# A change to a kernel

A Trainium2 kernel in raw Bass. Each change is traced through the code before it is run; then its result is given, and at the end why.

## The inputs

From the reference program:

~~~python
D_MODEL = 1024
BATCH = 1
SEQ = 512
DEPTH = 2
N_MIXERS = 2
HEAD_DIM = 64
ATTN_HEADS = D_MODEL // HEAD_DIM
ATTN_WIDTH = ATTN_HEADS * HEAD_DIM
DILATED_GROUPS = ((128, 1), (512, 4), (2048, 16))
N_GROUPS_A = len(DILATED_GROUPS)
ATTN_IN_COLS = 3 * N_GROUPS_A * ATTN_WIDTH + ATTN_WIDTH
REL_BUCKETS = 32
REL_MAX_DIST = 2048
SSM_WIDTH = D_MODEL
SSM_GROUP = 16
SSM_N_GROUPS = SSM_WIDTH // SSM_GROUP
SSM_STATE = 64
N_ATTN_LAYERS = (DEPTH + 1) // 2
N_SSM_LAYERS = DEPTH // 2
EPS = 1e-6
NEG = -1e30
DEPTH_2 = 4
N_MIXERS_2 = 3
N_A = (DEPTH_2 + 2) // N_MIXERS_2
N_B = (DEPTH_2 + 1) // N_MIXERS_2
N_C = DEPTH_2 // N_MIXERS_2
DA_HEADS = 8
DA_HEAD_DIM = 64
DA_QK = 2 * DA_HEADS * DA_HEAD_DIM
DA_V = DA_HEADS * 2 * DA_HEAD_DIM
HG_EXPAND = 128
HG_HEADS = D_MODEL // HG_EXPAND
HG_KDIM = HG_EXPAND
HG_VDIM = D_MODEL // HG_HEADS
HG_FDIM = HG_HEADS * HG_KDIM
HG_CHUNK = 64
SW_Q_HEADS = 16
SW_KV_HEADS = 2
SW_HEAD_DIM = 64
SW_GROUP = SW_Q_HEADS // SW_KV_HEADS
def setup_inputs(seed=0):
    out = dict(first_inputs(seed))
    for name, value in second_inputs(seed + 1).items():
        if name != "x":
            out[name + "_2"] = value
    return out
def setup_inputs(seed=0):
    import zlib
    import numpy as np
    out = dict(_drawn_inputs(seed))
    spreads = {}
    factors = {'ssm_a_re': 8.0,
     'ssm_b_glu': 8.0,
     'hg_lower_bound_2': 8.0,
     'da_subln_2': 8.0,
     'hg_gnorm_2': 8.0,
     'sw_sinks_2': 8.0}
    for name, (base, spread) in spreads.items():
        noise = np.random.default_rng([zlib.crc32(name.encode()), seed]).standard_normal(out[name].shape)
        drawn = base * np.exp(spread * noise) if base else spread * noise
        out[name] = jnp.asarray(drawn.astype(out[name].dtype))
    for name, factor in factors.items():
        out[name] = (out[name] * factor).astype(out[name].dtype)
    return out
~~~

## The kernel

This version passes the check below. Parts that the changes do not touch are left out, as marked.

~~~python
import math
from contextlib import ExitStack
import numpy as np
import concourse.bass as bass
from concourse import mybir
F32 = mybir.dt.float32
F32R = mybir.dt.float32r
I32 = mybir.dt.int32
ALU = mybir.AluOpType
ACT = mybir.ActivationFunctionType
AX = mybir.AxisListType
STAGES = ("attn", "ssm", "layer0", "layer1", "layer2", "layer3")
P = 128
S = 512
D = 1024
TT = S // P
KT = D // P
# ... lines 18 to 28 left out
SSM_N = S // SSM_T
# ... lines 30 to 32 left out
SW_ORDER = [h for j in range(4) for h in (2 * j, 2 * j + 1, 8 + 2 * j, 9 + 2 * j)]
def f_chunks(w):
    n = w.shape[1] // 256
    return w.reshape(KT, P, n, 256).transpose(2, 1, 0, 3).reshape(n, P, CHUNK)
def t_chunks(w):
    k, n = w.shape
    return w.reshape(k // 512, 4, P, n // 512, 512).transpose(3, 0, 2, 1, 4).reshape(-1, P, CHUNK)
def attn_chunks(w):
# ... lines 41 to 56 stand in the diff
    out = []
    for i in range(4):
        a, b = 2 * i, 2 * i + 1
        out.append(f_chunks(np.concatenate([q[:, a], k[:, a], q[:, b], k[:, b], v[:, a], v[:, b]], axis=1)))
    return np.concatenate(out)
def sw_chunks(w):
    q, k, v = w[:, :1024].reshape(D, 16, 64), w[:, 1024:1152], w[:, 1152:]
    cols = [k[:, :64], k[:, :64], k[:, 64:], k[:, 64:], v, v, q[:, SW_ORDER].reshape(D, 1024)]
    return f_chunks(np.concatenate(cols, axis=1))
def layer_rest_chunks(wo, up, down, gate, ple):
    parts = [t_chunks(wo)]
    for q in range(4):
        parts += [f_chunks(up[:, 1024 * q:1024 * (q + 1)]), t_chunks(down[1024 * q:1024 * (q + 1)])]
    parts += [t_chunks(gate), ple.reshape(2, P, D).transpose(1, 0, 2).reshape(1, P, CHUNK)]
    return np.concatenate(parts)
def pack_weights(i):
    g = lambda n: np.asarray(i[n])
# ... lines 74 to 76 left out
    if "ssm" in STAGES:
        parts += [f_chunks(g("ssm_w_in")[0]), f_chunks(g("ssm_w_glu")[0]), t_chunks(g("ssm_w_out")[0])]
    for layer in range(N_LAYERS):
        if f"layer{layer}" not in STAGES:
            continue
        kind, j = layer % 3, layer // 3
        if kind == 0:
            parts.append(da_chunks(g("da_w_in_2")[j]))
            wo = g("da_w_out_2")[j]
        elif kind == 1:
            w = g("hg_w_in_2")[j]
            parts += [f_chunks(w[:, :2048]), t_chunks(w[:, 2048:])]
# ... lines 89 to 108 left out
W1, W2 = 256, 128
L1, L2 = W1 + P - 1, W2 + P - 1
LA = L1 + 2 * L2
WD, WS = 512, 256
# ... lines 113 to 120 left out
    return np.concatenate(a, axis=1), np.concatenate(b, axis=1)
def hg_masks():
    m = np.zeros((P, HG_LEVELS + 1, P), np.int32)
    for lev in range(HG_LEVELS):
        c = P >> (lev + 1)
        for s in range(P):
            if (s // c) % 2 == 0:
                t0 = (s // c + 1) * c
# ... lines 129 to 137 left out
    def __init__(self, handle, base=0):
        self.h, self.base = handle, base
# ... lines 140 to 147 left out
        self.before, self.per, self.k0 = self.start + self.k, per, self.k
# ... lines 149 to 154 left out
def build(nc, t, out):
    ctx = ExitStack()
    with ctx:
        taken = {}
        def sb(name, shape, dt=F32, c=ctx):
            taken[name] = taken.get(name, 0) + 1
            return c.enter_context(nc.sbuf_tensor(name if taken[name] == 1 else f"{name}_{taken[name]}", shape, dt))
        def signal(name, base=0):
            s = Signal(ctx.enter_context(nc.semaphore(name)), base)
            if base:
                credited.append(s)
            return s
# ... lines 167 to 171 left out
        Y = sb("Y", [P, TT, D])
        YF = Y[:, :, :].rearrange("p a b -> p (a b)").rearrange("p (k s) -> p k s", k=KT)
# ... lines 174 to 176 left out
        ident = sb("ident", [P, P])
# ... lines 178 to 181 left out
        PS = [ctx.enter_context(nc.psum_tensor(f"bank{i}", [P, 512], F32)) for i in range(8)]
# ... lines 183 to 185 left out
        w_used = signal("w_used", CREDIT)
# ... lines 187 to 211 left out
        def load_chunk(sp, c, slot):
            sp.wait_ge(w_split.h, c - RAW + 1)
            sp.dma_start(raw[slot][:, :], t["weights"][bass.ds(c, 1)].rearrange("a p n -> p (a n)")).then_inc(raw_in[slot].h, 16)
# ... lines 215 to 220 left out
        def stream(eng, first, last, unit, one):
            last = min(last, NCH)
            n = (last - first) // unit
            if n >= 2:
                with eng.Fori(0, n) as i:
                    for j in range(unit):
                        one(i * unit + (first + j), first + j)
                first += n * unit
            for c in range(first, last):
                one(c, c)
# ... lines 231 to 238 left out
        def three(psum, hi_pairs, first, last):
            (sh, sl), (mh, ml) = hi_pairs
            nc.tensor.matmul(psum, sh, mh, start=first, stop=False)
            nc.tensor.matmul(psum, sl, mh, start=False, stop=False)
            return nc.tensor.matmul(psum, sh, ml, start=False, stop=last)
        def f_tile(psum, slot, m, xh=XTh, xl=XTl):
            for k in range(KT):
                c = slice(256 * k + P * m, 256 * k + P * m + P)
                last = three(psum, ((wh[slot][:, c], wl[slot][:, c]), (xh[:, k, :], xl[:, k, :])), k == 0, k == KT - 1)
            return last
        def v_tile(psum, slot, c0, n, tok):
            for k in range(KT):
                c = slice(256 * k + c0, 256 * k + c0 + n)
                last = three(psum, ((tok(XTh, k), tok(XTl, k)), (wh[slot][:, c], wl[slot][:, c])), k == 0, k == KT - 1)
            return last
        def t_tile(psum, slot, kks, xs, tok, first, last, width=512, c0=0, step=512):
            xh, xl = xs
            for n, (kk, k) in enumerate(kks):
                c = slice(step * kk + c0, step * kk + c0 + width)
                r = three(psum, ((tok(xh, k), tok(xl, k)), (wh[slot][:, c], wl[slot][:, c])),
                          first and n == 0, last and n == len(kks) - 1)
            return r
# ... lines 261 to 266 stand in the diff
            eng.wait_ge(bias_ds_stored.h, 16 * 2)
        def wait_bias_a_stored(eng):
            eng.wait_ge(bias_a_stored.h, 16 * 3)
        def setup(a_scope, b_scope):
            with ExitStack() as c:
# ... lines 272 to 276 left out
                made = signal("made")
                tables = signal("tables")
                with nc.Block() as block:
# ... lines 280 to 286 left out
                    def _(pool):
# ... lines 288 to 290 left out
                        link(pool.memset(ident[:, :], 0.0))
                        pool.memset(rb[32:33, :], 1.0).then_inc(made.h, 1)
                        pool.wait_ge(made.h, 1)
                        pool.affine_select(out=ident[:, :], in_=ident[:, :], compare_op=ALU.not_equal, fill=1.0,
# ... lines 295 to 340 left out
        SQ = st[:, 72:80].rearrange("p (h t) -> p h t", h=2)
# ... lines 342 to 344 left out
        def norm_phase(kind, gain=None, bc=(), extra=None, transposed=True, before_end=None):
            with ExitStack() as c:
# ... lines 347 to 349 left out
                ready, sums = b_p, a_b
                with nc.Block() as block:
# ... lines 352 to 377 left out
                    def _(act):
# ... lines 379 to 385 left out
                        if transposed:
                            for n in range(2 * TT):
# ... lines 388 to 394 left out
                                nc.scalar.activation(XTh[:, 4 * half:4 * half + 4, P * tt:P * tt + P],
                                                     s.rearrange("p (k c) -> p k c", k=4), ACT.Copy).then_inc(a_p.h, 1)
                    @block.vector
                    def _(dve):
# ... lines 399 to 418 left out
                        for tt in range(TT):
                            if kind == "pre":
                                dve.wait_ge(g_b.h, g_b.base + tt + 1)
                                r = st[:, tt:tt + 1]
                                v.tensor_scalar(N[:, tt, :], X[:, tt, :], r, None, ALU.mult).then_inc(ready.h, 1)
                            elif kind == "plain":
                                dve.sem_inc(ready.h, 1)
                            elif kind == "rms_add":
# ... lines 427 to 429 left out
                                v.tensor_tensor(X[:, tt, :], X[:, tt, :], N[:, tt, :], ALU.add).then_inc(ready.h, 1)
                            elif kind == "ln":
# ... lines 432 to 434 left out
                                v.scalar_tensor_tensor(X[:, tt, :], Y[:, tt, :], r, bc[1][:, :], ALU.mult, ALU.add).then_inc(ready.h, 1)
                            else:
# ... lines 437 to 444 left out
                                dve.sem_inc(ready.h, 1)
# ... lines 446 to 452 left out
                    if transposed:
                        @block.tensor
                        def _(pe):
                            for n in range(2 * TT):
                                tt, half = n // 2, n % 2
                                pe.wait_ge(ready.h, ready.base + tt + 1)
# ... lines 459 to 499 left out
        def out_product(alpha, bc, vecs, squares):
            c0 = pos[0]
            with nc.Block() as block:
# ... lines 503 to 512 left out
                def _(act):
                    load_vectors(act, bc, vecs)
                    if alpha is None:
                        link = InOrder(act, act_order)
                        for half in range(2):
                            for tt in range(TT):
                                act.wait_ge(b_a.h, b_a.base + 4 * half + tt + 1)
                                link(nc.scalar.activation(squares[:, :], Y[:, tt, 512 * half:512 * half + 512], ACT.Square,
                                                          scale=D ** -0.5, accum_out=SQ[:, half, tt:tt + 1]))
# ... lines 522 to 548 left out
        def ffn_products(bc, vecs):
            c0 = pos[0]
            with ExitStack() as c:
# ... lines 552 to 557 left out
                with nc.Block() as block:
# ... lines 559 to 588 left out
                    def _(act):
                        load_vectors(act, bc, vecs)
                        with act.Fori(0, 4) as q:
                            for u in range(8):
# ... lines 593 to 598 left out
                                nc.scalar.activation(HTh[:, u, :], Q[u % 2][:, :], ACT.Copy).then_inc(high_done.h, 1)
# ... lines 600 to 635 left out
        def ple_phase(layer):
            c0 = pos[0]
            with ExitStack() as c:
# ... lines 639 to 641 left out
                with nc.Block() as block:
# ... lines 643 to 662 left out
                    def _(act):
                        act.wait_ge(loaded.h, loaded.base + 16)
                        nc.scalar.activation(pTh[:, :, :], pT[:, :, :], ACT.Copy).then_inc(a_b.h, 1)
# ... lines 666 to 726 left out
        BIAS_IN, BIAS_USED, PROJ, PEV = (sigs[k] for k in ("bias_in", "bias_used", "proj", "pev"))
        def diff_attention(layer, j):
            c0 = pos[0]
            lam_init = 0.8 - 0.6 * math.exp(-0.3 * layer)
            with ExitStack() as c:
                RUNS, RUN = 4, 8
                QT = sb("QT", [P, 2, 2, S], F32, c)
                KTT = sb("KTT", [P, 2, 2, S], F32, c)
                V = sb("V", [P, 2, TT, 256], F32, c)
                B = sb("B", [P, 4, WD], F32, c)
                SC = sb("SC", [P, 2, 2, 512], F32, c)
                PT = sb("PT", [P, 2, 512], F32, c)
# ... lines 739 to 741 left out
                CH = (0, 0, 1, 1, 2, 2, 2, 2)
# ... lines 743 to 745 left out
                with nc.Block() as block:
# ... lines 747 to 753 left out
                    def _(pe):
                        def project(r, n):
                            ch = c0 + 3 * r + CH[n]
                            if n in (0, 2, 4):
                                arrived(pe, ch)
                            pe.wait_ge(PEV.h, PEV.base + RUN * r + n - 1)
# ... lines 760 to 764 left out
                        def run(r):
# ... lines 766 to 781 left out
                            def fill(j):
# ... lines 783 to 793 left out
                            wait(PEV, RUN)
# ... lines 795 to 800 left out
                    def _(act):
                        a = nc.scalar
                        def load_bias(r):
                            act.dma_start(B[:, :, :], bias_d[4 * r:4 * r + 4].rearrange("h p w -> p h w")).then_inc(BIAS_IN.h, 16)
                        def take(r, n):
                            if n in CHUNK_END:
                                act.wait_ge(w_used.h, CREDIT + c0 + 3 * r + CH[n] + 1)
                            else:
                                act.wait_ge(PROJ.h, PROJ.base + len(OTHERS) * r + OTHERS.index(n) + 1)
                            if n < 4:
                                dst, scale = ((QT, 0.125), (KTT, 1.0))[n % 2]
                                a.activation(dst[:, r % 2, n // 2, :], PS[n % 2][:, :], ACT.Copy, scale=scale).then_inc(PEV.h, 1)
                            else:
                                a.activation(V[:, r % 2, n - 4, :], PS[n % 2][:, 0:256], ACT.Copy).then_inc(PEV.h, 1)
                        def run(r):
# ... lines 816 to 824 left out
                            def copy_probs(n):
# ... lines 826 to 828 left out
                                a.activation(PT[:, n % 2, 0:w], PS[TBANK][:, 0:w], ACT.Copy).then_inc(PTC.h, 1)
                            def copy_out(n):
                                wait(PV, n + 1)
                                h = 2 * r + n // 4
                                a.activation(Y[:, n % 4, P * h:P * h + P], PS[OBANK][:, 0:P], ACT.Copy).then_inc(OEV.h, 1)
# ... lines 834 to 851 left out
                    def _(dve):
# ... lines 853 to 861 left out
                        with dve.Fori(0, 2) as i:
                            link.enter(i, 16 * 5 + 2)
                            for hp in range(2):
                                def wait(s, k, per=16):
                                    dve.wait_ge(s.h, i * per + (s.base + k))
                                def biased(n):
# ... lines 868 to 874 left out
                                    v.tensor_tensor(SC[:, n % 2, 1, 0:w], PS[3 + 2 * (n % 2)][:, 0:w], B[:, 2 * hh + 1, WD - w:WD], ALU.add).then_inc(SC_FREE.h, 1)
# ... lines 876 to 915 left out
        def window_jobs(e, q, k, v, bias):
            prev_diag, diag = bias[:, 0:W1], bias[:, P:W1]
            return [Job(e, [(q(0), k(0, 1), 0, P), (q(1), k(0, 2), P, 2 * P)],
                        [(0, 1, P, diag), (P, 1, 2 * P, prev_diag)], [(0, 1, P), (P, 1, 2 * P)],
                        [[(v(0), 0)], [(v(0), 1), (v(1), 2)]], 0, 3),
                    Job(e, [(q(2), k(1, 2), 0, 2 * P), (q(3), k(2, 2), 2 * P, 2 * P)],
                        [(0, 2, 2 * P, prev_diag)], [(0, 2, 2 * P)],
                        [[(v(1), 0), (v(2), 1)], [(v(2), 2), (v(3), 3)]], 2, 4)]
        def residue_job(e, q, k, v, bias, stat):
            return Job(e, [(q(r), k(r), P * r, P) for r in range(4)], [(0, 4, P, bias)], [(0, 4, P)],
                       [[(v(r), r)] for r in range(4)], stat, 4)
        def bands(ap, first, n, w):
            return ap[:, first:first + n * w].rearrange("p (n w) -> p n w", n=n)
        DEPTH, SBANKS = 3, (2, 3, 5)
        class RowAttention:
            def __init__(self, jobs, SC, PT, stats, sink=None):
                self.jobs, self.SC, self.PT, self.stats, self.sink = jobs, SC, PT, stats, sink
# ... lines 933 to 941 stand in the diff
                    r.then_inc(SC_DONE.h, 1)
                def transposes(n):
                    at(PNORM, n + 1)
                    at(PTC, n)
                    for k in range(J[n].ntiles):
# ... lines 947 to 952 stand in the diff
                    for q, terms in enumerate(J[n].values):
                        for m, (v, tile) in enumerate(terms):
                            r = nc.tensor.matmul(PS[6][lo:lo + 64, P * q:P * q + P], v, PT[:, n % 2, P * tile:P * tile + P],
                                                 start=(m == 0), stop=(m == len(terms) - 1))
                    r.then_inc(PV.h, 1)
                pe_jobs(len(J), DEPTH, scores, transposes, values, fill)
# ... lines 959 to 998 left out
            def act(self, at, copy_to, link=None, drain=lambda j: None):
# ... lines 1000 to 1016 left out
                def copy_probs(n):
# ... lines 1018 to 1020 left out
                    a.activation(PT[:, n % 2, 0:w], PS[4][:, 0:w], ACT.Copy).then_inc(PTC.h, 1)
# ... lines 1022 to 1027 left out
        def dilated_attention():
            c0 = pos[0]
            with ExitStack() as c:
                O3 = sb("O3", [P, 3, 8, S], F32, c)
                MX = sb("MX", [P, HEADS, 12], F32, c)
                SM = sb("SM", [P, HEADS, 12], F32, c)
# ... lines 1034 to 1070 stand in the diff
                    def ends(half, n):
                        return n == len(tiles[half]) - 1 or tiles[half][n + 1][2] != tiles[half][n][2]
                    n_proj = sum(not ends(h, n) for h in range(2) for n in range(len(tiles[h])))
                    def proj_before(half, n):
                        return sum(not ends(h, m) for h in range(half + 1) for m in range(len(tiles[h])) if h < half or m <= n)
                    def project(pe, i, di, half, n):
                        kind, x, ch, m, _ = tiles[half][n]
                        k = n + len(first) * half
                        if n == 0 or tiles[half][n - 1][2] != ch:
# ... lines 1080 to 1093 stand in the diff
                        if ends(half, n):
                            act.wait_ge(w_used.h, i * 10 + (10 * di + CREDIT + c0 + ch + 1))
                        else:
                            act.wait_ge(PROJ.h, i * n_proj + (n_proj * di + PROJ.base + proj_before(half, n)))
                        bank = PS[(n + len(first) * half) % 2]
# ... lines 1099 to 1112 stand in the diff
                        return [n for n, x in enumerate(tiles[half]) if x[4] == j]
                    with nc.Block() as block:
                        @block.sync
                        def _(sp):
                            sp_stream(sp, 40)
# ... lines 1118 to 1122 left out
                        def _(pe):
                            def one_pass(i, last):
                                for half in range(2):
                                    def at(s, k):
                                        pe.wait_ge(s.h, i * (2 * RUN) + (s.base + RUN * half + k))
                                    def fill(j):
# ... lines 1129 to 1138 stand in the diff
                        @block.scalar
                        def _(act):
                            a = nc.scalar
                            def load_bias(i, di, half):
                                act.dma_start(B[:, :, :], bias_a[bass.ds(i * 4 + (4 * di + 2 * half), 2)].rearrange("h p w -> p h w")).then_inc(BIAS_IN.h, 16)
                            def one_pass(i, last):
                                for half in range(2):
                                    def at(s, k):
                                        act.wait_ge(s.h, i * (2 * RUN) + (s.base + RUN * half + k))
                                    def copy_to(n, psum):
                                        j = att[half].jobs[n]
                                        lo = 64 * j.e
# ... lines 1151 to 1157 stand in the diff
                                            act.wait_ge(BIAS_USED.h, i * 2 + (BIAS_USED.base + half + 1))
# ... lines 1159 to 1171 stand in the diff
                        @block.vector
                        def _(dve):
                            link = InOrder(dve, dve_order)
                            with dve.Fori(0, PASSES) as i:
                                link.enter(i, sum(x.dve_links() for x in att))
                                for half in range(2):
                                    def at(s, k):
                                        dve.wait_ge(s.h, i * (2 * RUN) + (s.base + RUN * half + k))
                                    def head_done(n):
                                        if n >= RUN - 2:
                                            e = n - (RUN - 2)
                                            for dst, kind in ((MX, 0), (SM, 2)):
                                                nc.vector.tensor_copy(dst[:, bass.ds(i * 4 + (2 * half + e), 1), :].rearrange("p a s -> p (a s)"),
                                                                      stats[:, e, kind, :])
                                    att[half].dve(at, link, lambda: dve.wait_ge(BIAS_IN.h, i * 32 + (BIAS_IN.base + 16 * (half + 1))),
# ... lines 1187 to 1191 left out
                    PEV.base += 4 * n_tiles
# ... lines 1193 to 1197 left out
        def combine_groups(O3, MX, SM):
            with ExitStack() as c:
                LR = sb("LR", [HEADS, 3, S], F32, c)
                M = sb("M", [HEADS, S], F32, c)
                sel = sb("sel", [HEADS, 8, P], F32, c)
                acc = sb("acc", [P, 2, S], F32, c)
                sg = sb("sg", [P, 2, S], F32, c)
                with nc.Block() as block:
# ... lines 1206 to 1209 left out
                    def _(act):
# ... lines 1211 to 1214 left out
                        for p in range(8):
                            if p >= 2:
                                act.wait_ge(tile2_free.h, tile2_free.base + p - 1)
                            a.activation(sg[:, p % 2, :], YF[:, p, :], ACT.Sigmoid).then_inc(a_b.h, 1)
                            act.wait_ge(b_a.h, b_a.base + 2 + p)
                            a.activation(XTh[:, p, :], acc[:, 0, :], ACT.Copy).then_inc(a_p.h, 1)
# ... lines 1221 to 1235 left out
                    def _(dve):
# ... lines 1237 to 1247 left out
                        v.tensor_tensor(LR[:, :, :], LR[:, :, :], M[:, :].unsqueeze(1).to_broadcast([HEADS, 3, S]), ALU.subtract).then_inc(b_a.h, 1)
# ... lines 1249 to 1252 left out
                        v.tensor_tensor(LR[:, :, :], LR[:, :, :], M[:, :].unsqueeze(1).to_broadcast([HEADS, 3, S]), ALU.mult).then_inc(b_p.h, 1)
# ... lines 1254 to 1275 left out
        def sliding_attention():
            c0 = pos[0]
            with ExitStack() as c:
                Q = sb("Q", [P, 2, S], F32, c)
                KK = sb("KK", [P, 2, S], F32, c)
                V = sb("V", [P, TT, P], F32, c)
                B = sb("B", [P, 4, WS], F32, c)
                SC = sb("SC", [P, DEPTH, 512], F32, c)
                PT = sb("PT", [P, 2, 512], F32, c)
# ... lines 1285 to 1297 left out
                att = RowAttention(js, SC, PT, stats, sink=lambda x: sk[:, x.head:x.head + 1])
                RUNS, RUN = 4, 8
                STEP = (1, 5)
                with nc.Block() as block:
# ... lines 1302 to 1308 left out
                    def _(pe):
                        for n in range(6):
                            if n in (0, 2):
                                arrived(pe, c0 + n // 2)
                            pe.wait_ge(PEV.h, PEV.base + n - 1)
# ... lines 1314 to 1318 left out
                        def project(r, m):
                            if m == 0:
                                arrived(pe, c0 + 2 + r)
                            pe.wait_ge(PEV.h, PEV.base + 6 + 2 * r + m - 1)
# ... lines 1323 to 1326 left out
                        for r in range(RUNS):
                            def at(s, k):
                                pe.wait_ge(s.h, s.base + RUN * r + k)
                            def fill(j):
                                if j in STEP and r + 1 < RUNS:
                                    project(r + 1, STEP.index(j))
                            pe.wait_ge(PEV.h, PEV.base + 6 + 2 * r + 2)
                            att.pe(at, fill)
                    @block.scalar
                    def _(act):
                        a = nc.scalar
                        link = InOrder(act, act_order)
                        def load_bias(r):
                            for kv in range(2):
                                h = 2 * r + 8 * kv
                                act.dma_start(B[:, 2 * kv:2 * kv + 2, :], bias_s[h:h + 2].rearrange("h p w -> p h w")).then_inc(BIAS_IN.h, 16)
                        def take(r, m):
# ... lines 1344 to 1349 left out
                            a.activation(Q[:, m, :], PS[m][:, :], ACT.Copy, scale=0.125).then_inc(PEV.h, 1)
                        act.dma_start(sinks[:, :], t["sw_sinks_2"][0].partition_broadcast(P)).then_inc(loaded.h, 16)
                        load_bias(0)
                        for n in range(6):
# ... lines 1354 to 1357 left out
                            if n < 2:
                                a.activation(KK[:, n, :], PS[n % 2][:, :], ACT.Copy).then_inc(PEV.h, 1)
                            else:
                                a.activation(V[:, n - 2, :], PS[n % 2][:, 0:P], ACT.Copy).then_inc(PEV.h, 1)
                        take(0, 0)
                        take(0, 1)
                        for r in range(RUNS):
# ... lines 1365 to 1377 left out
                            att.act(at, copy_to, link, drain)
                        link.done()
                    @block.vector
                    def _(dve):
                        link = InOrder(dve, dve_order)
                        dve.wait_ge(loaded.h, loaded.base + 16)
                        with dve.Fori(0, RUNS) as i:
# ... lines 1385 to 1391 left out
                            att.dve(at, link, bias_wait, lambda: dve.sem_inc(BIAS_USED.h, 1), lambda n: None)
# ... lines 1393 to 1403 left out
        def split_features(src, gate=None):
            with nc.Block() as block:
                @block.scalar
                def _(act):
                    for k in range(KT):
                        nc.scalar.activation(XTh[:, k, :], src(k), ACT.Copy).then_inc(a_b.h, 1)
# ... lines 1410 to 1547 left out
        def hgrn_heads(QF, KIN, LF, IV, masks):
            PD, AE, DW, WF, LVF, KHC, TK, UD, SR, OE, DVE_TICK, POOL_TICK = (
                hg_lv[k] for k in ("pd", "ae", "dw", "wf", "lf", "kht", "tk", "ud", "sr", "oe", "dt", "pt"))
            with ExitStack() as c:
# ... lines 1552 to 1565 left out
                with nc.Block() as block:
# ... lines 1567 to 1585 left out
                    def _(act):
                        a = nc.scalar
                        def out(i, b):
                            at(act, WF, i, SL, SL * (b + 1))
                            a.activation(Y[:, :, bass.ds(i * 256 + P * b, P)], PS[6 + b][:, :].rearrange("p (n v) -> p n v", n=TT),
                                         ACT.Copy).then_inc(OE.h, 1)
                        with act.Fori(0, 4) as i:
                            for b in range(2):
                                for n in range(SL):
# ... lines 1595 to 1610 left out
                                    if n == 3:
                                        at(act, TK, i, 1, b + 1)
                                        a.activation(KHT[:, :, :], PS[4][:, 0:3 * P].rearrange("p (n k) -> p n k", n=3), ACT.Copy).then_inc(KHC.h, 1)
# ... lines 1614 to 1723 left out
        def ssm_prepare_and_project(E, RD):
# ... lines 1725 to 1732 left out
            with ExitStack() as c:
# ... lines 1734 to 1744 left out
                T = sb("T", [P, 2, SSM_PAIRS * SSM_N // 2], F32, c)
# ... lines 1746 to 1750 left out
                with nc.Block() as block:
                    @block.sync
                    def _(sp):
# ... lines 1754 to 1757 left out
                        def lag_store(p, first):
                            sp.wait_ge(HC.h, p + (HC.base + 1))
                            sp.dma_start(lag_kernel[:, bass.ds(first, 2 * QP), :], HS[:, :, :]).then_inc(ST2.h, 16)
                        def one_pass(i, b):
# ... lines 1762 to 1767 left out
                            sp.dma_start(ssm_in[:, bass.ds(i * (2 * QP) + QP * b, QP)], W2T[:, :, :, :]).then_inc(ST3.h, 16)
                        one_pass(0, 0)
                        with sp.Fori(0, PASSES // 2 - 1) as i:
# ... lines 1771 to 1778 left out
                            sp.dma_start(ssm_in[:, bass.ds(i * (2 * QP) + 2 * QP, QP)], W2T[:, :, :, :]).then_inc(ST3.h, 16)
# ... lines 1780 to 1796 left out
                    def _(act):
# ... lines 1798 to 1802 left out
                        a.activation(s_[:, 4, :], s_[:, 1, :], ACT.Exp, scale=float(SSM_T)).then_inc(a_b.h, 1)
                        act.wait_ge(b_a.h, b_a.base + 2)
                        a.activation(s_[:, 6, :], s_[:, 5, :], ACT.Sin)
                        a.activation(s_[:, 7, :], s_[:, 5, :], ACT.Sin, scale=0.5).then_inc(a_b.h, 1)
                        def take(i, b, d, z):
                            for m in range(2):
# ... lines 1809 to 1812 left out
                                if z:
                                    o = YF[:, bass.ds(i * 4 + (4 * d - 8 + 2 * b + m), 1), :].rearrange("p a s -> p (a s)")
                                    a.activation(o, PS[m][:, :], ACT.Copy).then_inc(tile_free.h, 1)
                                else:
                                    a.activation(UF[:, 4 * d + 2 * b + m], PS[m][:, :].rearrange("p (n s) -> p s n", s=SSM_T), ACT.Copy).then_inc(tile_free.h, 1)
                        def copy_v(i, b, d=0):
                            for n in range(2):
# ... lines 1820 to 1822 left out
                                a.activation(W2T[:, 2 * n:2 * n + 2, :, :].rearrange("p a b c -> p (a b c)"), PS[2 + n][:, :], ACT.Copy).then_inc(W2C.h, 1)
# ... lines 1824 to 2001 left out
        def ssm_core(E, RD, c):
# ... lines 2003 to 2014 left out
            Z = sb("Z", [P, 2, FP, SSM_N], F32, c)
            T = sb("T2", [P, 2, FP, SSM_N], F32, c)
            with nc.Block() as block:
                @block.sync
                def _(sp):
# ... lines 2020 to 2022 left out
                    def load_in(p, b):
                        sp.dma_start(MI[:, b], ssm_in[:, bass.ds(p, FP)]).then_inc(LD[b].h, 16)
                    def load_out(p, b):
                        sp.dma_start(MO[:, b], ssm_out[:, bass.ds(p, FP)]).then_inc(LO[b].h, 16)
# ... lines 2027 to 2097 left out
                def _(dve):
# ... lines 2099 to 2101 left out
                    with dve.Fori(0, 4) as i:
                        link.enter(i, 2 * 13)
                        for b in range(2):
# ... lines 2105 to 2107 left out
                            t0, t1 = T[:, 0], T[:, 1]
# ... lines 2109 to 2122 left out
                            z0, z1, t0, t1 = Z[:, 0, :, n1], Z[:, 1, :, n1], T[:, 0, :, n1], T[:, 1, :, n1]
# ... lines 2124 to 2274 left out
~~~

## The check

Each version is built for the chip and then run in the instruction-level simulator with its race detector on. The run must end, and the outputs must be finite and agree with the reference within bounds. A version can fail by a data race, a semaphore race, a deadlock, NaN or inf, wrong values, a read of memory that it has not written, or a refusal by the build. The simulator fills memory that was never written with NaN and refuses most reads of bytes that still belong to an earlier tile.

## Change 1, to the kernel above

~~~diff
--- before.py
+++ after.py
@@ -41,16 +41,9 @@
     qkv = w[:, :9216].reshape(D, 3, 3, 8, P)
     z = w[:, 9216:].reshape(D, 8, P)
     out = []
-    for i in range(4):
-        cols = []
-        for p in (2 * i, 2 * i + 1):
-            qk = [[qkv[:, 0, g, p], qkv[:, 1, g, p]] for g in range(3)]
-            cols += [qkv[:, 2, 0, p], qkv[:, 2, 1, p]] + qk[0]
-            cols += [z[:, p], z[:, p + 1]] if p == 2 * i else []
-            cols += qk[1]
-            cols += [qkv[:, 2, 2, p], qkv[:, 2, 2, p + 1]] if p == 2 * i else []
-            cols += qk[2]
-        out.append(f_chunks(np.concatenate(cols, axis=1)))
+    for p in range(8):
+        q, k, v = ([qkv[:, n, g, p] for g in range(3)] for n in range(3))
+        out.append(f_chunks(np.concatenate([v[0], z[:, p], v[1], q[0], k[0], q[1], k[1], v[2], q[2], k[2]], axis=1)))
     return np.concatenate(out)
 def da_chunks(w):
     q, k, v = (w[:, 1024 * j:1024 * (j + 1)].reshape(D, 8, P) for j in range(3))
@@ -261,6 +254,7 @@
         def natural(tt):
             return lambda x, k: x[:, k, P * tt:P * tt + P]
         bias_a_stored = signal("bias_a_stored")
+        v_turned, v_placed = signal("v_turned"), signal("v_placed")
         bias_ds_stored = signal("bias_ds_stored")
         def wait_bias_stored(eng):
             wait_bias_a_stored(eng)
@@ -933,9 +927,10 @@
             def stat(self, j, kind):
                 x = self.jobs[j]
                 return self.stats[:, x.e, kind, x.stat:x.stat + x.nstat]
-            def pe(self, at, fill=lambda j: None):
+            def pe(self, at, fill=lambda j: None, ready=lambda n: None, placed=lambda n: None):
                 J, SC, PT = self.jobs, self.SC, self.PT
                 def scores(n):
+                    ready(n)
                     at(SC_FREE, max(n - DEPTH + 1, 0))
                     for q, k, c, w in J[n].scores:
                         r = nc.tensor.matmul(PS[SBANKS[n % DEPTH]][:, c:c + w], q, k, start=True, stop=True)
@@ -947,6 +942,7 @@
                         r = nc.tensor.transpose(PS[4][:, P * k:P * k + P], SC[:, n % DEPTH, P * k:P * k + P], ident[:, :])
                     r.then_inc(TR.h, 1)
                 def values(n):
+                    placed(n)
                     at(PTC, n + 1)
                     at(OEV, n)
                     lo = 64 * J[n].e
@@ -1034,37 +1030,37 @@
                 with ExitStack() as c2:
                     QK = sb("QK", [P, 6, S], F32, c2)
                     V = sb("V", [P, TT, 2, 3, P], F32, c2)
-                    V2 = sb("V2", [P, TT, P], F32, c2)
                     B = sb("B", [P, 2, 512], F32, c2)
                     SC = sb("SC", [P, DEPTH, 512], F32, c2)
                     PT = sb("PT", [P, 2, 512], F32, c2)
                     stats = sb("stats", [P, 2, 4, 12], F32, c2)
-                    def g0(ap, t0):
+                    VT = sb("VT", [P, S], F32, c2)
+                    def block(ap, t0):
                         return ap[:, P * t0:P * t0 + P]
-                    def g1(ap, r):
-                        return ap[:, r::4]
+                    def by_residue(ap):
+                        return ap.rearrange("p (l r) -> p r l", r=4)
+                    def residues(ap):
+                        return ap.rearrange("p (r l) -> p r l", r=4)
                     def jobs(half):
                         by_group = [[], [], []]
                         for e in range(2):
                             lo = 64 * e
                             qk = lambda n: QK[lo:lo + 64, n, :]
                             vv = lambda g: (lambda r: V[:, r, half, g, lo:lo + 64])
-                            by_group[0] += window_jobs(e, (lambda b, q=qk(0): g0(q, b)),
+                            by_group[0] += window_jobs(e, (lambda b, q=qk(0): block(q, b)),
                                                        (lambda b, n, k=qk(1): k[:, P * b:P * b + n * P]), vv(0), B[:, e, 0:W1])
-                            by_group[1].append(residue_job(e, (lambda r, q=qk(2): g1(q, r)), (lambda r, k=qk(3): g1(k, r)), vv(1), B[:, e, W1:384], 4))
-                            by_group[2].append(residue_job(e, (lambda r, q=qk(4): g1(q, r)), (lambda r, k=qk(5): g1(k, r)), vv(2), B[:, e, 384:512], 8))
+                            by_group[1].append(residue_job(e, (lambda r, q=qk(2): block(q, r)), (lambda r, k=qk(3): block(k, r)), vv(1), B[:, e, W1:384], 4))
+                            by_group[2].append(residue_job(e, (lambda r, q=qk(4): block(q, r)), (lambda r, k=qk(5): block(k, r)), vv(2), B[:, e, 384:512], 8))
                         for g in range(3):
                             for n, x in enumerate(by_group[g]):
                                 x.group, x.part = g, n % 2
                         return by_group[0] + by_group[1] + by_group[2]
                     att = [RowAttention(jobs(h), SC, PT, stats) for h in range(2)]
-                    def qk_pair(g, ch, steps):
-                        return [("qk", 2 * g, ch, 0, steps[0]), ("qk", 2 * g + 1, ch, 1, steps[1])]
-                    def v_tiles(kind, ch, steps):
-                        return [(kind, tt, ch, 0, steps[tt]) for tt in range(TT)]
-                    first = (v_tiles("v01", 0, (-1, -1, 0, 0)) + qk_pair(0, 1, (1, 1)) + [("z", 0, 2, 0, 2), ("z", 1, 2, 1, 3)]
-                             + qk_pair(1, 3, (3, 4)) + v_tiles("v2", 4, (4, 5, 5, 6)) + qk_pair(2, 5, (6, 7)))
-                    second = (v_tiles("v01", 6, (-1, -1, -1, 0)) + qk_pair(0, 7, (1, 2)) + qk_pair(1, 8, (3, 4)) + qk_pair(2, 9, (5, 6)))
+                    one = [("v", 0, 0, 0, -1), ("z", 0, 0, 1, 0), ("v", 1, 1, 0, 1), ("qk", 0, 1, 1, 2), ("qk", 1, 2, 0, 2),
+                           ("qk", 2, 2, 1, 3), ("qk", 3, 3, 0, 4), ("v", 2, 3, 1, 5), ("qk", 4, 4, 0, 6), ("qk", 5, 4, 1, 7)]
+                    first = one
+                    second = [(kind, x, ch + 5, m, step) for kind, x, ch, m, step in one]
+                    V_TILE, V_STEP, QK_TILE = (0, 2, 7), (0, 2, 6), (4, 6, 9)
                     tiles = [first, second]
                     PASSES, RUN = 4, 8
                     n_tiles = len(first) + len(second)
@@ -1080,14 +1076,17 @@
                             pe.wait_ge(w_split.h, i * 10 + (10 * di + c0 + ch + 1))
                         pe.wait_ge(PEV.h, i * n_tiles + (n_tiles * di + PEV.base + k - 1))
                         bank, slot = PS[k % 2], (c0 + ch) % SPLIT
-                        if kind in ("qk", "z"):
-                            r = f_tile(bank[:, :], slot, m)
-                        elif kind == "v01":
-                            v_tile(bank[:, 0:P], slot, 0, P, lambda X_, kk: g0(X_[:, kk, :], x))
-                            r = v_tile(bank[:, P:2 * P], slot, P, P, lambda X_, kk: g1(X_[:, kk, :], x))
-                        else:
-                            r = v_tile(bank[:, 0:256], slot, 0, 256, lambda X_, kk: g1(X_[:, kk, :], x))
+                        r = f_tile(bank[:, :], slot, m)
                         r.then_inc((w_used if ends(half, n) else PROJ).h, 1)
+                    def turn_v(pe, i, di, half, g):
+                        pe.wait_ge(PEV.h, i * n_tiles + (n_tiles * di + PEV.base + len(first) * half + V_TILE[g] + 1))
+                        pe.wait_ge(v_placed.h, i * 6 + (6 * di + v_placed.base + 3 * half + g))
+                        for r in range(TT):
+                            x = nc.tensor.transpose(PS[7][:, P * r:P * r + P], VT[:, P * r:P * r + P], ident[:, :])
+                        x.then_inc(v_turned.h, 1)
+                    def place_v(act, i, di, half, g):
+                        act.wait_ge(v_turned.h, i * 6 + (6 * di + v_turned.base + 3 * half + g + 1))
+                        nc.scalar.activation(V[:, :, half, g, :], residues(PS[7][:, :]), ACT.Copy).then_inc(v_placed.h, 1)
                     def take(act, i, di, half, n, at=None):
                         a = nc.scalar
                         kind, x, ch, _, _ = tiles[half][n]
@@ -1099,14 +1098,13 @@
                         if kind == "qk":
                             if at is not None:
                                 at(SC_DONE, 4 + 2 * (x // 2))
-                            a.activation(QK[:, x, :], bank[:, :], ACT.Copy, scale=(0.125, 1.0)[x % 2]).then_inc(PEV.h, 1)
+                            o, s = (QK[:, x, :], bank[:, :]) if x < 2 else (residues(QK[:, x, :]), by_residue(bank[:, :]))
+                            a.activation(o, s, ACT.Copy, scale=(0.125, 1.0)[x % 2]).then_inc(PEV.h, 1)
                         elif kind == "z":
-                            a.activation(YF[:, bass.ds(i * 2 + (2 * di + x), 1), :].rearrange("p a s -> p (a s)"), bank[:, :], ACT.Copy).then_inc(PEV.h, 1)
-                        elif kind == "v01":
-                            a.activation(V[:, x, half, 0:2, :], bank[:, 0:256].rearrange("p (g e) -> p g e", g=2), ACT.Copy).then_inc(PEV.h, 1)
+                            a.activation(YF[:, bass.ds(i * 2 + (2 * di + half), 1), :].rearrange("p a s -> p (a s)"), bank[:, :], ACT.Copy).then_inc(PEV.h, 1)
                         else:
-                            a.activation(V[:, x, 0, 2, :], bank[:, 0:P], ACT.Copy)
-                            a.activation(V2[:, x, :], bank[:, P:2 * P], ACT.Copy).then_inc(PEV.h, 1)
+                            o, s = (VT[:, :], bank[:, :]) if x == 0 else (residues(VT[:, :]), by_residue(bank[:, :]))
+                            a.activation(o, s, ACT.Copy).then_inc(PEV.h, 1)
                     def next_half(half, last):
                         return None if last and half == 1 else (half, 1 - half)
                     def at_step(half, j):
@@ -1129,10 +1127,21 @@
                                         to = next_half(half, last)
                                         for n in (at_step(to[1], j) if to else ()):
                                             project(pe, i, to[0], to[1], n)
-                                    pe.wait_ge(PEV.h, i * n_tiles + (PEV.base + len(first) + len(second) * half))
-                                    att[half].pe(at, fill)
+                                        if to and j in V_STEP:
+                                            turn_v(pe, i, to[0], to[1], V_STEP.index(j))
+                                    def ready(n):
+                                        g = max(n - 2, 0) // 2
+                                        if n in (0, 4, 6):
+                                            pe.wait_ge(PEV.h, i * n_tiles + (PEV.base + len(first) * half + QK_TILE[g] + 1))
+                                    def placed(n):
+                                        g = max(n - 2, 0) // 2
+                                        if n in (0, 4, 6):
+                                            pe.wait_ge(v_placed.h, i * 6 + (v_placed.base + 3 * half + g + 1))
+                                    att[half].pe(at, fill, ready, placed)
                             for n in range(len(first)):
                                 project(pe, 0, 0, 0, n)
+                                if n - 1 in V_TILE:
+                                    turn_v(pe, 0, 0, 0, V_TILE.index(n - 1))
                             with pe.Fori(0, PASSES - 1) as i:
                                 one_pass(i, False)
                             one_pass(PASSES - 1, True)
@@ -1151,7 +1160,7 @@
                                         o = O3[lo:lo + 64, j.group, bass.ds(i * 2 + half, 1), :].rearrange("p a s -> p (a s)")
                                         if j.group == 0:
                                             return a.activation(o[:, 256 * j.part:256 * j.part + 256], psum, ACT.Copy)
-                                        return a.activation(o.rearrange("p (l r) -> p r l", r=4), psum.rearrange("p (r l) -> p r l", r=4), ACT.Copy)
+                                        return a.activation(o.rearrange("p (l r) -> p l r", r=4), psum.rearrange("p (r l) -> p l r", r=4), ACT.Copy)
                                     def drain(j):
                                         to = next_half(half, last)
                                         if to and j == RUN - 2:
@@ -1159,13 +1168,14 @@
                                             load_bias(i, to[0], to[1])
                                         for n in (at_step(to[1], j) if to else ()):
                                             take(act, i, to[0], to[1], n, at)
-                                    if half == 1:
-                                        act.wait_ge(PEV.h, i * n_tiles + (PEV.base + len(first)))
-                                        a.activation(V[:, :, 1, 2, :], V2[:, :, :], ACT.Copy)
+                                        if to and j in V_STEP:
+                                            place_v(act, i, to[0], to[1], V_STEP.index(j))
                                     att[half].act(at, copy_to, drain=drain)
                             load_bias(0, 0, 0)
                             for n in range(len(first)):
                                 take(act, 0, 0, 0, n)
+                                if n - 1 in V_TILE:
+                                    place_v(act, 0, 0, 0, V_TILE.index(n - 1))
                             with act.Fori(0, PASSES - 1) as i:
                                 one_pass(i, False)
                             one_pass(PASSES - 1, True)
~~~

### Trace

1. Hunks in order.
- `attn_chunks`: eight groups of ten 128-column blocks, so 8 × 5 chunks of 256.
- New signals `v_turned` and `v_placed`.
- `RowAttention.pe`: hooks `ready(n)` and `placed(n)`.
- Buffers: `V2` leaves, `VT [P, S]` enters; `QK[2..5]` are read with `block`.
- Tile lists: ten per half; `V_TILE`, `V_STEP`, `QK_TILE`.
- `project`: only `f_tile`. New `turn_v` (PE, `PS[7]`) and `place_v` (ACT).
- `take`: residue order for group 1 and 2 tiles; v goes to `VT`; z goes to YF index `2i+half`.
- PE pass: one PEV wait is replaced by the hooks. ACT pass: output copy views change and the V2 copy leaves.

2. Do the weight columns match the tiles? The order is `v[0], z, v[1], q[0], k[0], q[1], k[1], v[2], q[2], k[2]`. Chunk 0 is v0|z, 1 is v1|q0, 2 is k0|q1, 3 is k1|v2, 4 is q2|k2. The list `one` gives v0 (0,m0), z (0,m1), v1 (1,0), qk0 (1,1), qk1 (2,0), qk2 (2,1), qk3 (3,0), v2 (3,1), qk4 (4,0), qk5 (4,1), with even x as q and odd as k. All ten agree. The second half adds 5, so pair p = 2i+half begins at chunk 10i+5·half, and z goes to `i * 2 + (2 * di + half)`. The total is 40 chunks, as in `sp_stream(sp, 40)`.

3. Counts. Each half has five chunk ends and five other tiles, so `n_proj` is 10 and w_used rises 10 a pass, which the `i * 10` waits expect. `n_tiles` is 20, and the tail's `PEV.base += 4 * n_tiles` follows it. Bank parity is k % 2 in `project` and `(n + len(first) * half) % 2` in `take`: equal, with 20 even. Tile k waits for PEV ≥ k-1, the evacuation of tile k-2 in the same bank.

4. Name hazard: `def block(ap, t0)` is followed by `with nc.Block() as block`, the same local name. Does any lambda call it after the rebinding? `window_jobs` and `residue_job` evaluate `q(r)` and `k(r)` inside their list displays, during `att = [RowAttention(jobs(h), ...)]`, which precedes the Block. The later functions use only `residues`, `by_residue` and explicit slices. The old name's value is finished with by then.

5. V layout. `f_tile` leaves [feature, token] in the bank. For x = 0 `VT` is natural; for x = 1 and 2, `residues(VT)` = `by_residue(bank)` puts token 4l+r at 128r+l, with views [128,4,128] on both sides. The transpose of block r gives `PS[7][l, 128r+feature]`, and `place_v` writes `V[l, r, half, g, feature]` through another [128,4,128] pair. Job values read `V[:, r, half, g, lo:lo+64]`, token 4l+r for groups 1 and 2 and 128r+l for group 0. This equals the former `g0`/`g1` choice. QK has the same permutation, and `block(q, r)` is the old `[:, r::4]`.

6. Output copy: old `o[(l r)] -> r l` against `psum[(r l)] -> r l`; new is the same pairing iterated l then r. Element 4l+r still takes 128r+l. Only the walk differs; ScalarE may read strided fp32 PSUM.

7. VT, first trips. The ACT prologue is take 0, take 1, place 0, take 2, take 3, place 1, ..., take 7, take 8, place 2. PE is project 0, project 1, turn 0 (PEV ≥ 1, v_placed ≥ 0), project 2 (PEV ≥ 1), project 3 (PEV ≥ 2), turn 1 (PEV ≥ 3, v_placed ≥ 1). Can take 2 overwrite VT while turn 0 reads? ACT passed `v_turned ≥ 1` in place 0 before it, and that increment sits on the last of four transposes; matmuls complete in order. Before turn 1 writes `PS[7]`, `v_placed ≥ 1` certifies that ACT read it. Turn 2 needs PEV ≥ 8 and v_placed ≥ 2, which take 7 and place 1 supply.

8. Middle trip, pass 1, half 1: `to` = (1, 0). Turn g waits for PEV ≥ 20+20+0+V_TILE[g]+1 and v_placed ≥ 6+6+0+g = 12+g. Placements so far: 3 prologue, 6 in pass 0, and 3 in pass 1 half 0, which is 12. `placed` in pass 2 half 0 wants 12+g+1, exactly that placement. In the last pass half 0 fills half 1, reaching 24, and half 1 has `to` None. Its jobs ask for at most 18+3+3 = 24. No count is left unmet.

9. Does the tighter turn wait close a cycle? The body of `pe_jobs` and the ACT loop are left out, so their interleaving is not visible. At fill(0) the turn needs tile 0 from drain(-1); at fill(2) it needs tile 2 from drain(1), already demanded by project 4; at fill(6) it needs tile 7 from drain(5). The removed `first` list had the same reach: its tile 3 at step 0 needed tile 1 from step -1, and tile 14 at step 6 needed tile 12 from step 5. `place_v` in drain(j) needs fill(j), the reach a take has already. SC_DONE 4, 6, 8 are awaited at steps 2, 3, 6; the old lists awaited them as early as 1, 3, 5.

10. The removed start-of-half PEV wait. Who now guards QK reads? Job 0 waits for tile 4 (PEV count 5, covering q0 and k0), job 4 for tile 6 (covers 5 and 6), job 6 for tile 9. The remaining jobs 1–3, 5, 7 follow on the same queue after a monotone count. Overwrites are held by `at(SC_DONE, 4 + 2 * (x // 2))`: group 0 has four jobs, groups 1 and 2 two each, so 4, 6, 8 cover all readers.

11. V reads: `placed` at jobs 0, 4, 6 gives g = 0, 1, 2. Rewriting `V[:, :, half', g]` concerns readers in the previous half; ACT's earlier output copies of that half had to await their PV results, though their printed lines are partly omitted. The old code wrote V at step -1, the new one not before step 0.

12. Legality and space. `PS[7]` is outside banks 0, 1, {2,3,5}, 4 and 6, so it has no other user in this phase. Transposes are fp32 with the fp32 `ident`, as for `SC`, and PSUM writes by PE are fp32. ACT reads PSUM and writes SBUF. VT takes 2048 bytes where V2 held 4·128·4 = 2048. Two more semaphores are small beside the 256 on the core, of which some are reserved, their values stay at 24, and neither base needs advancing when `N_ATTN_LAYERS` is 1. `sliding_attention` calls `att.pe(at, fill)` and gets harmless defaults.

13. Weighing: no suspicion survived. The riskiest access is ACT's rewriting of the single `VT`, closed by `act.wait_ge(v_turned.h, ...)` in `place_v` before each later v take. Residual doubt lies in the unseen `pe_jobs` ordering and register demand of the added `i * 6` waits. The forecast is a pass.

Verdict before the run: it passes the check (chance of passing: 87 in 100).

### Result

The version passed the check. It also gave the right result on a Trainium2 chip.

## Why change 1 passed

A near version failed with a data race:

~~~text
RaceCondition: Single-core race (core 0)
WRITE(VT) without proper synchronization with prior op READ(VT) which is PE instruction #85, but this WRITE is only synchronized with PE instructions through #84.
Prior Instruction I-428 :  PE Matmult wait:S[v_placed]>=0 out=[dt.float32@bank7_set:[[512, 128], [1, 128]]] in=[dt.float32@ident_set:[[128, 128], [1, 128]], dt.float32@VT_set:[[512, 128], [1, 128]]] start_tensor_calc=True stop_tensor_calc=True is_transpose=True tile_size=(128, 128) tile_position=(0, 0) 
[cut]
~~~

From that version to this one (the hunks that bear on the fault; 3 others are left out):

~~~diff
--- before.py
+++ after.py
@@ -44,5 +44,5 @@
     for p in range(8):
         q, k, v = ([qkv[:, n, g, p] for g in range(3)] for n in range(3))
-        out.append(f_chunks(np.concatenate([v[0], v[1], q[0], k[0], q[1], k[1], v[2], q[2], k[2], z[:, p]], axis=1)))
+        out.append(f_chunks(np.concatenate([v[0], z[:, p], v[1], q[0], k[0], q[1], k[1], v[2], q[2], k[2]], axis=1)))
     return np.concatenate(out)
 def da_chunks(w):
@@ -1055,9 +1057,9 @@
                         return by_group[0] + by_group[1] + by_group[2]
                     att = [RowAttention(jobs(h), SC, PT, stats) for h in range(2)]
-                    one = [("v", 0, 0, 0, -1), ("v", 1, 0, 1, 0), ("qk", 0, 1, 0, 1), ("qk", 1, 1, 1, 2), ("qk", 2, 2, 0, 3),
-                           ("qk", 3, 2, 1, 3), ("v", 2, 3, 0, 4), ("qk", 4, 3, 1, 5), ("qk", 5, 4, 0, 6), ("z", 0, 4, 1, 7)]
+                    one = [("v", 0, 0, 0, -1), ("z", 0, 0, 1, 0), ("v", 1, 1, 0, 1), ("qk", 0, 1, 1, 2), ("qk", 1, 2, 0, 2),
+                           ("qk", 2, 2, 1, 3), ("qk", 3, 3, 0, 4), ("v", 2, 3, 1, 5), ("qk", 4, 4, 0, 6), ("qk", 5, 4, 1, 7)]
                     first = one
                     second = [(kind, x, ch + 5, m, step) for kind, x, ch, m, step in one]
-                    V_TILE, V_STEP = (0, 1, 6), (0, 1, 5)
+                    V_TILE, V_STEP, QK_TILE = (0, 2, 7), (0, 2, 6), (4, 6, 9)
                     tiles = [first, second]
                     PASSES, RUN = 4, 8
~~~

The fragile place is the single buffer `VT`. ACT writes it in `take` for each v tile, and PE reads it in `turn_v`. PE signals that it has finished with `v_turned`, awaited in `place_v`, so no v take whose own projection PE issues before the turn may stand between a v tile and its `place_v`.

This version turns and places one tile late (`if n - 1 in V_TILE`); no printed hunk changes that line, so the near version is read as doing the same. In the near version tile 1 was `("v", 1, 0, 1, 0)`. The prologue on ACT ran take 0, take 1, place 0, and take 1 wrote `VT` after waiting only for the projection of tile 1. PE's transposes for group 0 come after that projection. The message fits: the read is a transpose from `VT` into bank 7 with `v_placed` >= 0, which is `turn_v` for g = 0 in the prologue. The write is ordered only through PE #84, one instruction before #85. That the writer is take 1 is likely, since the message does not name it.

Here tile 1 is `("z", 0, 0, 1, 0)`, which writes YF. The next v tile is 2, and its take follows place 0, whose `act.wait_ge(v_turned.h, ...)` covers all four transposes. The q tiles 3 and 8 follow v tiles 2 and 7 in the same way. The rule comes from the code and the message.

The trace in hindsight. The forecast was right. Step 7 decided it: it ran the ACT order take 0, take 1, place 0, take 2 and closed the `VT` overwrite with `v_turned >= 1`. It did not say that this works because tile 1 is z rather than v. Step 9 rested on the left-out body of `pe_jobs` and the ACT loop, and step 11 partly on left-out lines. The pass settles, for this build, the doubts about unseen interleaving and about registers for the `i * 6` waits.

To carry over. When a single staging buffer is drained one tile late, list the consumer engine's takes in order and check that no other write to that buffer falls between a tile's take and the wait for its reader.
